# Two-layer modulated network: Fourier-convolution mixer, S5 scan, GLU and feed-forward blocks

A Trainium2 kernel in Tile, and a series of changes to it. Each change is traced through the code, then its result is given.

The kernel keeps 1024 channels as eight 128-partition tiles over 1152 tokens, worked in three chunks of 384. Products through `mm3` run on the tensor engine as three F32R matmuls on high and low parts, accumulating in six `mm` banks, while two `ax` banks serve transposes, statistics and small products. In `ffn`, `pump` advances a generator of side work; `fill` is such a generator and runs `table_steps`, which builds the S5 tables for eight groups of four batches, stores them to DRAM, and computes the 48 column blocks of `modt[1]` with `ada_block`. All semaphores and slots come from the tile framework: a tile takes a slot of its tag at its first write and frees it when its accessors are done.

## The inputs

The reference program's inputs, by name, type and shape:

~~~text
x_prompt: float32 [1, 128, 1024]
x_sample: float32 [1, 1024, 1024]
state_ssm: float32 [1, 1, 2, 64, 64, 2]
c: float32 [1, 1024]
c_ctx: float32 [1024]
w_ada: float32 [2, 1024, 6144]
b_ada: float32 [2, 6144]
norm1_g: float32 [2, 1024]
norm2_g: float32 [2, 1024]
final_g: float32 [1024]
w_in_mix: float32 [1, 1024, 2048]
w_conv: float32 [1, 3, 512]
w_out_mix: float32 [1, 1024, 1024]
ssm_lambda_re: float32 [1, 2, 64, 64]
ssm_lambda_im: float32 [1, 2, 64, 64]
ssm_log_step: float32 [1, 2, 64]
ssm_b_re: float32 [1, 2, 64, 64, 16]
ssm_b_im: float32 [1, 2, 64, 64, 16]
ssm_c_re: float32 [1, 2, 64, 16, 64]
ssm_c_im: float32 [1, 2, 64, 16, 64]
ssm_d: float32 [1, 1024]
w_glu: float32 [1, 1024, 2048]
w_ffn_in: float32 [2, 1024, 5632]
w_ffn_out: float32 [2, 2816, 1024]
~~~

## The kernel

This version passes the check below. Parts that the changes do not touch are left out, as marked.

~~~python
import math
from contextlib import ExitStack
import numpy as np
import concourse.bass as bass
import concourse.tile as tile
from concourse import mybir
from concourse.masks import make_identity
from concourse._compat import with_exitstack
F32 = mybir.dt.float32
F32R = mybir.dt.float32r
I32 = mybir.dt.int32
AF = mybir.ActivationFunctionType
OP = mybir.AluOpType
PSUM = bass.MemoryType.PSUM
DRAM = bass.MemoryType.DRAM
D = 1024
NF = D // 128
LAT = 1024
CTX = 128
TOK = LAT + CTX
CW = 384
NCH = TOK // CW
DFF = 2816
NH = DFF // 128
GRID = 64
EPS = 1e-6
T8 = 8
NC_LAT = LAT // T8
NC_CTX = CTX // T8
UW = NC_CTX + 1 + NC_LAT
W = UW + 1
LX = NC_CTX + 1
SLOT = 8 * W
def segs(ch):
    lo, hi = ch * CW, (ch + 1) * CW
    out = []
    if lo < LAT:
        out.append((lo, min(hi, LAT), 0))
    if hi > LAT:
        out.append((max(lo, LAT), hi, 1))
    return out
@with_exitstack
# ... lines 43 to 49 left out
):
    nc = tc.nc
    V, S, G, PE = nc.vector, nc.scalar, nc.gpsimd, nc.tensor
    uid = [0]
    def nm(p):
        uid[0] += 1
        return f"{p}{uid[0]}"
    const = ctx.enter_context(tc.tile_pool(name="const", bufs=1))
    dram = ctx.enter_context(tc.tile_pool(name="dram", bufs=1, space=DRAM))
    psp = ctx.enter_context(tc.tile_pool(name="psp", bufs=1, space=PSUM))
    wp = ctx.enter_context(tc.tile_pool(name="wp", bufs=2))
    xp = ctx.enter_context(tc.tile_pool(name="xp", bufs=8))
    sqp = ctx.enter_context(tc.tile_pool(name="sqp", bufs=3))
    rqp = ctx.enter_context(tc.tile_pool(name="rqp", bufs=16))
    def bank(p="mm"):
        return psp.tile([128, 512], F32, tag="mm", name=nm(p), bufs=6)
    def aux(p="ax"):
        return psp.tile([128, 512], F32, tag="ax", name=nm(p), bufs=2)
    def xtile(p="x"):
        return xp.tile([128, TOK], F32, tag="x", name=nm(p))
    ident = const.tile([128, 128], F32, name="ident")
    make_identity(nc, ident)
    ones = const.tile([128, 1], F32, name="ones")
    V.memset(ones, 1.0)
    vec_a = const.tile([128, 96], F32, name="vec_a")
    vec_b = const.tile([128, 64], F32, name="vec_b")
    modt = [const.tile([128, 48, 2], F32, name=f"modt{l}") for l in range(2)]
    scale_t = [const.tile([128, 4, 8, 2], F32, name=f"scalet{l}") for l in range(2)]
    cond = const.tile([128, 8, 32], F32, name="cond")
    sel = const.tile([128, 2], F32, name="sel")
    N1, N2, FG, WC = 0, 16, 32, 40
    NVB = 52
    def load_w(src, k0, nk, c0, ncol):
        raw = wp.tile([128, 1024], F32, tag="wraw", name=nm("wraw"))
        r3 = raw[:, :nk * ncol].rearrange("p (k c) -> p k c", k=nk)
        nc.sync.dma_start(r3, src[k0 * 128:(k0 + nk) * 128, c0:c0 + ncol].rearrange("(k p) c -> p k c", p=128))
        hi = wp.tile([128, 1024], F32R, tag="whi", name=nm("whi"))
        lo = wp.tile([128, 1024], F32R, tag="wlo", name=nm("wlo"))
        n = nk * ncol
        S.activation(hi[:, :n], raw[:, :n], AF.Copy)
        V.tensor_sub(lo[:, :n], raw[:, :n], hi[:, :n].bitcast(F32))
        return (hi[:, :n].rearrange("p (k c) -> p k c", k=nk), lo[:, :n].rearrange("p (k c) -> p k c", k=nk))
    def mm3(ps, w, wk, wc, xs, start, stop):
        wh = w[0][:, wk, wc:wc + 128]
        wl = w[1][:, wk, wc:wc + 128]
        PE.matmul(ps, wh, xs[0], start=start, stop=False)
        PE.matmul(ps, wh, xs[1], start=False, stop=False)
        PE.matmul(ps, wl, xs[0], start=False, stop=stop)
    def gemm_tile(w, wc, h, ch):
        ps = bank()
        for k in range(NF):
            mm3(ps[:, :CW], w, k, wc, h[k][ch], k == 0, k == NF - 1)
        return ps[:, :CW]
    class Pools:
        def __init__(self, hp, act, tmp, nt=4, na=24, ns=0):
            self.hp, self.act, self.tmp, self.nt, self.na, self.ns = hp, act, tmp, nt, na, ns
        def a(self, p, dt=F32):
            return self.act.tile([128, CW], dt, tag="a", name=nm(p), bufs=self.na)
        def h(self, p, dt=F32):
            return self.hp.tile([128, CW], dt, tag="h", name=nm(p), bufs=48)
        def s(self, p, dt=F32):
            return self.act.tile([128, CW], dt, tag="s", name=nm(p), bufs=self.ns) if self.ns else self.a(p, dt)
        def t(self, p):
            return self.tmp.tile([128, CW], F32, tag="tmp", name=nm(p), bufs=self.nt)
        def pair(self, p, src, lo_eng=None, alloc=None):
            alloc = alloc or self.h
            hi, lo = alloc(p + "h", F32R), alloc(p + "l", F32R)
            S.activation(hi, src, AF.Copy)
            (lo_eng or V).tensor_sub(lo, src, hi.bitcast(F32))
            return hi, lo
    def rsqrt(v, n):
        i1 = rqp.tile([128, 12], I32, tag="rq", name=nm("rq"))
        i2 = rqp.tile([128, 12], I32, tag="rq", name=nm("rq"))
        a = rqp.tile([128, 12], F32, tag="rq", name=nm("rq"))
        V.tensor_scalar(i1[:, :n], v.bitcast(I32), 1, None, op0=OP.arith_shift_right)
        V.tensor_scalar(i2[:, :n], i1[:, :n], -1.0, 1597463007.0, op0=OP.mult, op1=OP.add)
        y = i2[:, :n].bitcast(F32)
        for _ in range(3):
            V.tensor_mul(a[:, :n], y, y)
            V.scalar_tensor_tensor(a[:, :n], a[:, :n], -0.5, v, op0=OP.mult, op1=OP.mult)
            V.scalar_tensor_tensor(y, a[:, :n], 1.5, y, op0=OP.add, op1=OP.mult)
        return y
    class Norm:
        def __init__(self, P):
            self.P, self.r, self.sq = P, {}, {}
            self.ssq = [sqp.tile([128, CW], F32, tag="ssq", name=nm("ssq")) for _ in range(NCH)]
        def add(self, xt, f, ch):
            lo, hi = ch * CW, (ch + 1) * CW
            if f == 0:
                S.activation(self.ssq[ch], xt[:, lo:hi], AF.Square)
                return
            sq = self.P.s("sq")
            S.activation(sq, xt[:, lo:hi], AF.Square)
            if f < NF - 1:
                G.tensor_add(self.ssq[ch], self.ssq[ch], sq)
            else:
                self.sq[ch] = sq
        def finish(self, ch):
            ps = aux("nst")
            sq = self.sq.pop(ch)
            for j in range(3):
                for part in (self.ssq[ch], sq):
                    PE.matmul(ps[:, j:j + 1], part[:, j * 128:(j + 1) * 128], ones, start=part is not sq, stop=part is sq)
            v = rqp.tile([128, 12], F32, tag="rq", name=nm("v"))
            V.tensor_scalar(v[:, :3], ps[:, :3], 1.0 / D, EPS, op0=OP.mult, op1=OP.add)
            self.r[ch] = rsqrt(v[:, :3], 3)
        def scale(self, ch):
            return spread(self.r[ch])
    def spread(r):
        rb = aux("nrb")
        for j in range(3):
            PE.transpose(rb[:, j * 128:(j + 1) * 128], r[:, j:j + 1].to_broadcast([128, 128]), ident)
        return rb
    def modulated(P, rb, ch, xs, l, which, h):
        sc = scale_t[l]
        lo, hi = ch * CW, (ch + 1) * CW
        for f in range(NF):
            t = P.t("t")
            V.tensor_mul(t, xs[f][:, lo:hi], rb[:, :CW])
            for a, b, s in segs(ch):
                S.activation(t[:, a - lo:b - lo], t[:, a - lo:b - lo], AF.Identity,
                             scale=sc[:, which, f, s:s + 1], bias=modt[l][:, 24 * which + f, s:s + 1])
            h[f][ch] = P.pair("h", t, G if f % 2 else V)
    def newh():
        return [[None] * NCH for _ in range(NF)]
# ... lines 175 to 195 left out
    def ada_slice(P, l, s, eng=None):
        ps = aux("ada")
        for k in range(8):
            raw = P.s("araw")
            (eng or nc.sync).dma_start(raw, w_ada[l, k * 128:(k + 1) * 128, s * CW:(s + 1) * CW])
            j = k % 4
            PE.matmul(ps[32 * j:32 * j + 32, :CW], cond[:, k, :], raw, start=(k < 4), stop=(k >= 4))
        row = P.t("arow")
        S.activation(row, ps[:, :CW], AF.Copy)
        po = aux("adat")
        for i in range(3):
            PE.matmul(po[:, 2 * i:2 * i + 2], row[:, 128 * i:128 * i + 128], sel, start=True, stop=True)
        V.tensor_add(modt[l][:, 3 * s:3 * s + 3, :], po[:, :6].rearrange("p (i s) -> p i s", s=2),
                     vec_a[:, 48 * l + 3 * s:48 * l + 3 * s + 3, None].to_broadcast([128, 3, 2]))
    def ada_load(pool, l, s):
        raw = pool.tile([128, 8, 128], F32, tag="araw", name=nm("araw"), bufs=1)
        nc.scalar.dma_start(raw, w_ada[l, :, s * 128:s * 128 + 128].rearrange("(k p) c -> p k c", p=128))
        return raw
    def ada_block(P, l, s, raw):
        ps = aux("ada")
        for k in range(8):
            j = k % 4
            PE.matmul(ps[32 * j:32 * j + 32, :128], cond[:, k, :], raw[:, k, :], start=(k < 4), stop=(k >= 4))
        row = P.t("arow")[:, :128]
        S.activation(row, ps[:, :128], AF.Copy)
        po = aux("adat")
        PE.matmul(po[:, 0:2], row, sel, start=True, stop=True)
        V.tensor_scalar(modt[l][:, s, :], po[:, 0:2], vec_a[:, 48 * l + s:48 * l + s + 1], None, op0=OP.add)
    def ada_scale(l, which):
        V.tensor_scalar(scale_t[l][:, which], modt[l][:, 24 * which + 8:24 * which + 16, :], 1.0, None, op0=OP.add)
        g0 = (N1 if which == 0 else N2) + 8 * l
        V.tensor_mul(scale_t[l][:, which], scale_t[l][:, which],
                     vec_b[:, g0:g0 + 8, None].to_broadcast([128, 8, 2]))
    def gate(l, which, f, s):
        return modt[l][:, 24 * which + 16 + f, s:s + 1]
    sgn_col = const.tile([128, 1], F32, name="sgn_col")
    nc.scalar.dma_start(sgn_col, dft_edge)
    def mixer(P, big, x, h, norm2, hn):
        def bslot(p):
            return big.tile([128, TOK], F32, tag="b", name=nm(p))
        small = P.tmp.tile([128, 256], F32, tag="dsm", name="dsm", bufs=1)
        nc.scalar.dma_start(small, dft_small)
        z = []
        zps = P.tmp.tile([128, 512], F32, tag="zps", name="zps", bufs=1)
        zed = P.tmp.tile([128, 4, 2], F32, tag="zed", name="zed", bufs=1)
        s_l = 1.0 / math.sqrt(LAT * 128)
        def four_in(i):
            w = load_w(w_in_mix[0], 0, NF, 1536 + i * 128, 128)
            ft = bslot("f")
            for ch in range(NCH):
                S.activation(ft[:, ch * CW:(ch + 1) * CW], gemm_tile(w, 0, h, ch), AF.Copy)
            fo = bslot("ff")
            V.tensor_add(fo[:, 1:512], ft[:, 1:512], ft[:, 1023:512:-1])
            V.tensor_copy(fo[:, 0:513:512], ft[:, 0:513:512])
            V.memset(fo[:, 513:514], 0.0)
            V.tensor_sub(fo[:, 514:1025], ft[:, 1:512], ft[:, 1023:512:-1])
            return ft, fo
        def channel_dft(i, ft, fo):
# ... lines 254 to 267 left out
            S.activation(zed[:, i, 1:2], ps[:, 128:129], AF.Copy, scale=-s_l)
            z.append([zt[q // 3][:, (q % 3) * 128:(q % 3 + 1) * 128] for q in range(9)])
        def conv_part(i):
            wg = load_w(w_in_mix[0], 0, NF, i * 128, 128)
            wv = load_w(w_in_mix[0], 0, NF, 1024 + i * 128, 128)
            qs = []
            for ch in range(NCH):
# ... lines 275 to 279 left out
                for a, b, s in segs(ch):
# ... lines 281 to 285 left out
                    V.scalar_tensor_tensor(qv[:, :, :wd - 1], pv[:, :, 1:], vec_b[:, WC + 8 + i:WC + 9 + i],
                                           qv[:, :, :wd - 1], op0=OP.mult, op1=OP.add)
                qs.append(q)
            wo = load_w(w_in_mix[0], 0, NF, 512 + i * 128, 128)
            for ch in range(NCH):
# ... lines 291 to 301 left out
        for i in range(1, 4):
            ada_slice(P, 0, 8 + 2 * i, nc.scalar)
            cv.append(conv_part(i))
            ada_slice(P, 0, 9 + 2 * i, nc.scalar)
        ada_scale(0, 1)
        dc = [bslot("dc") for _ in range(4)]
        for half in range(2):
            for m, src in enumerate((dft_cos, dft_sin)):
                nc.scalar.dma_start(dc[2 * m + half][:, :1024].rearrange("p (k c) -> p k c", k=2),
                                    src[half * 256:(half + 1) * 256].rearrange("(k p) c -> p k c", p=128))
# ... lines 312 to 334 left out
        for ch in range(NCH):
            for o in range(NF):
                w = load_w(w_out_mix[0], 0, NF, o * 128, 128)
                update(x, o, ch, gemm_tile(w, 0, y, ch), 0, 0)
                norm2.add(x[o], o, ch)
                if ch and o == 0:
                    norm2.finish(ch - 1)
                if ch and o == 1:
                    modulated(P, norm2.scale(ch - 1), ch - 1, x, 0, 1, hn)
        norm2.finish(NCH - 1)
        modulated(P, norm2.scale(NCH - 1), NCH - 1, x, 0, 1, hn)
    def update(x, o, ch, ps, l, which):
        for a, b, s in segs(ch):
            V.scalar_tensor_tensor(x[o][:, a:b], ps[:, a - ch * CW:b - ch * CW], gate(l, which, o, s),
                                   x[o][:, a:b], op0=OP.mult, op1=OP.add)
    def ffn(P, l, x, h, norm_next, steps=None, nsteps=0, at_end=None, per_chunk=None):
        hid = {}
        done = [0.0, 0.0]
        def pump(work):
            done[0] += work
            while steps is not None and done[1] < nsteps * min(1.0, done[0] / (NH * NCH * 2 * 24 + NH * NF * NCH * 3)):
                done[1] += 1
                next(steps, None)
        def inner(j):
            wg = load_w(w_ffn_in[l], 0, NF, j * 128, 128)
            wu = load_w(w_ffn_in[l], 0, NF, DFF + j * 128, 128)
            hid[j] = []
            for ch in range(NCH):
                sg = P.t("sg")
                S.activation(sg, gemm_tile(wg, 0, h, ch), AF.Silu)
                pump(24)
                V.tensor_mul(sg, sg, gemm_tile(wu, 0, h, ch))
                hid[j].append(P.pair("hid", sg, alloc=P.a))
                pump(24)
        def outer(j0, last):
# ... lines 370 to 372 left out
            for o, ch in order:
# ... lines 374 to 377 left out
                if last:
                    norm_next.add(x[o], o, ch)
                    if ch and o == 2:
                        norm_next.finish(ch - 1)
                    if ch and o == 4 and per_chunk:
                        per_chunk(ch - 1)
                    if ch == NCH - 1 and o == NF - 1:
                        norm_next.finish(ch)
                pump(6)
            hid.pop(j0), hid.pop(j0 + 1)
        for j in range(NH):
            inner(j)
            if j >= 2 and j % 2 == 0:
                outer(j - 2, False)
        if steps is not None:
# ... lines 393 to 397 left out
    rho = const.tile([128, 64], F32, name="rho")
    e_d = dram.tile([8, 2, 128, 1024], F32, name="e_d")
    f_d = dram.tile([8, 2, 128, 1024], F32, name="f_d")
    t_d = dram.tile([8, 2, 128, 8 * W], F32, name="t_d")
    m_d = dram.tile([8, 16, T8, 8, 128], F32, name="m_d")
    u_d = dram.tile([8, 128, T8, UW], F32, name="u_d")
    yd_d = dram.tile([8, 128, T8, UW], F32, name="yd_d")
    x_d = dram.tile([8, 128, TOK], F32, name="x_d")
    def exp_poly(P, x, n):
        def t(p, dt=F32):
            return P.s(p, dt)[:, :n]
# ... lines 409 to 412 left out
        V.tensor_scalar(k, k, -12582912.0, None, op0=OP.add)
        yield
        V.scalar_tensor_tensor(r, k, -0.693359375, xc, op0=OP.mult, op1=OP.add)
        V.scalar_tensor_tensor(r, k, 2.12194440e-4, r, op0=OP.mult, op1=OP.add)
        cs = [1.0 / math.factorial(i) for i in range(8)]
        V.tensor_scalar(p, r, cs[7], None, op0=OP.mult)
        for i in range(6, 0, -1):
            V.scalar_tensor_tensor(p, p, cs[i], r, op0=OP.add, op1=OP.mult)
            if i % 3 == 1:
                yield
        V.tensor_scalar(k, k, 127.0, 8388608.0, op0=OP.add, op1=OP.mult)
        V.tensor_copy(ki, k)
        V.scalar_tensor_tensor(p, p, 1.0, ki.bitcast(F32), op0=OP.add, op1=OP.mult)
        return p
    def sincos(P, a, n):
        def t(p):
            return P.s(p)[:, :n]
# ... lines 430 to 433 left out
        for bits in (8, 8, 8):
            e = math.floor(math.log2(rest))
            q = 2.0 ** (e - bits + 1)
            parts.append(math.floor(rest / q) * q)
            rest -= parts[-1]
        parts.append(rest)
        V.tensor_scalar(k, a, 1.0 / two_pi, 12582912.0, op0=OP.mult, op1=OP.add)
        V.tensor_scalar(k, k, -12582912.0, None, op0=OP.add)
        V.scalar_tensor_tensor(r, k, -parts[0], a, op0=OP.mult, op1=OP.add)
        yield
        for q in parts[1:]:
            V.scalar_tensor_tensor(r, k, -q, r, op0=OP.mult, op1=OP.add)
        yield
        V.tensor_mul(z, r, r)
        c_s = [(-1.0) ** i / math.factorial(2 * i + 1) for i in range(9)]
        c_c = [(-1.0) ** i / math.factorial(2 * i) for i in range(10)]
        V.tensor_scalar(sn, z, c_s[8], None, op0=OP.mult)
        for i in range(7, 0, -1):
            V.scalar_tensor_tensor(sn, sn, c_s[i], z, op0=OP.add, op1=OP.mult)
            if i % 3 == 1:
                yield
        V.scalar_tensor_tensor(sn, sn, 1.0, r, op0=OP.add, op1=OP.mult)
        V.tensor_scalar(cn, z, c_c[9], None, op0=OP.mult)
        for i in range(8, 0, -1):
            V.scalar_tensor_tensor(cn, cn, c_c[i], z, op0=OP.add, op1=OP.mult)
            if i % 3 == 1:
                yield
        V.tensor_scalar(cn, cn, 1.0, None, op0=OP.add)
        return sn, cn
    def state_layout(dst0, dst1, dup):
        ps = aux("sl")
        PE.transpose(ps[:, :128], dup, ident)
        V.tensor_copy(dst0, ps[0:64, 0:64])
        V.tensor_copy(dst1, ps[64:128, 64:128])
    class Tables:
        def __init__(self, pool):
            def t(n, k):
                return pool.tile([128, k, 64], F32, name=n, bufs=1)
            self.pf = [t("pf0", 10), t("pf1", 10)]
            self.pe = [t("pe0", 8), t("pe1", 8)]
            self.t2 = [t("t20", 8), t("t21", 8)]
            self.w = [t("w0", 1), t("w1", 1)]
        def build(self, P, pool):
            def sm(p, k=1):
                return pool.tile([128, k, 64], F32, tag=p, name=nm(p), bufs=1)
            lam = []
            for i, src in enumerate((ssm_lambda_re, ssm_lambda_im)):
                dup = pool.tile([128, 128], F32, tag="dup", name=nm("dup"), bufs=2)
# ... lines 482 to 484 left out
                state_layout(lm[0:64, 0, :], lm[64:128, 0, :], dup)
                lam.append(lm)
            st = sm("st")
            for d in range(2):
                nc.scalar.dma_start(st[64 * d:64 * d + 64, 0, :],
                                    ssm_log_step[0, d:d + 1, :].to_broadcast([64, 64]))
            yield
            step = yield from exp_poly(P, st[:, 0, :], 64)
            V.tensor_scalar(lam[0], lam[0], -1e-4, None, op0=OP.min)
            ang, a4 = sm("ang", 11), sm("a4", 4)
# ... lines 495 to 498 left out
            for m in range(1, 4):
                V.tensor_scalar(a4[:, m, :], a4[:, 0, :], float(2 ** m), None, op0=OP.mult)
            yield
            pw = [sm("pw0", 9), sm("pw1", 9)]
            mag = (yield from exp_poly(P, a4.rearrange("p k g -> p (k g)"), 256)).rearrange("p (k g) -> p k g", g=64)
            V.tensor_copy(rho, mag[:, 3, :])
            V.memset(pw[0][:, 0, :], 1.0)
            V.memset(pw[1][:, 0, :], 0.0)
            yield
            for r0, r1 in ((0, 4), (4, 8), (8, 11)):
                n = (r1 - r0) * 64
                sn, cn = yield from sincos(P, ang[:, r0:r1, :].rearrange("p k g -> p (k g)"), n)
                for m in range(r0, r1):
                    s1 = sn[:, (m - r0) * 64:(m - r0 + 1) * 64]
# ... lines 513 to 516 left out
                    if m >= 3:
                        V.tensor_copy(self.t2[0][:, m - 3, :], c1)
                        V.tensor_copy(self.t2[1][:, m - 3, :], s1)
                yield
            tm = sm("tm")
            for e, i, j in ((3, 2, 1), (5, 4, 1), (6, 4, 2), (7, 4, 3)):
# ... lines 523 to 527 left out
                V.tensor_add(pw[1][:, e, :], pw[1][:, e, :], tm[:, 0, :])
                yield
            for i in range(2):
                V.memset(self.pf[i][0:64, 9, :], 0.0)
# ... lines 532 to 550 left out
            V.tensor_mul(self.w[1], self.w[1], dn)
            yield
    def cmul(dst, a, b, c, d, tmp, op):
        V.tensor_mul(dst, a, b)
        V.tensor_mul(tmp, c, d)
        V.tensor_tensor(dst, dst, tmp, op=op)
    def table_steps(P, pool, tb):
        dcol = pool.tile([64, 32], F32, name="dcol", bufs=1)
        idb = pool.tile([64, 16], F32, name="idb", bufs=1)
# ... lines 560 to 563 left out
        def wt(p):
            return pool.tile([128, CW], F32, tag="wt", name=nm(p), bufs=4)
        def fetch(f):
            raw, nat = [], []
            for i in range(2):
                br = pool.tile([128, 8, 16], F32, tag=f"br{i}", name=nm("br"), bufs=1)
                cn = P.s("cn")[:, :128]
                for d in range(2):
                    bsrc = (ssm_b_re, ssm_b_im)[i]
                    csrc = (ssm_c_re, ssm_c_im)[i]
                    nc.scalar.dma_start(br[64 * d:64 * d + 64], bsrc[0, d, 8 * f:8 * f + 8].rearrange("g p c -> p g c"))
                    nc.scalar.dma_start(cn[:, 64 * d:64 * d + 64],
                                        csrc[0, d, 8 * f:8 * f + 8].rearrange("g c p -> (g c) p"))
                raw.append(br)
                nat.append(cn)
            return raw, nat
        def prepare(f, raw, nat):
            ps = aux("ct")
            ct, bb = [], []
            for i in range(2):
                PE.transpose(ps[:, 128 * i:128 * i + 128], nat[i], ident)
            for i in range(2):
                ctt = pool.tile([128, 8, 16], F32, tag=f"ct{i}", name=nm("ct"), bufs=1)
                S.activation(ctt.rearrange("p g c -> p (g c)"), ps[:, 128 * i:128 * i + 128], AF.Copy)
                ct.append(ctt)
                bb.append(pool.tile([128, 8, 16], F32, tag=f"bb{i}", name=nm("bb"), bufs=1))
            w = [tb.w[i][:, 0, 8 * f:8 * f + 8, None].to_broadcast([128, 8, 16]) for i in range(2)]
            tmp = P.s("tb")[:, :128].rearrange("p (g c) -> p g c", c=16)
            cmul(bb[0], raw[0], w[0], raw[1], w[1], tmp, OP.subtract)
            cmul(bb[1], raw[0], w[1], raw[1], w[0], tmp, OP.add)
            return ct, bb
        def batch(f, q, ct, bb):
            g0, l0 = 8 * f + 2 * q, 2 * q
            B = [bb[i][:, l0:l0 + 2, :, None].to_broadcast([128, 2, 16, 8]) for i in range(2)]
            C = [ct[i][:, l0:l0 + 2, None, :].to_broadcast([128, 2, 10, 16]) for i in range(2)]
# ... lines 599 to 602 left out
            e = [wt("e")[:, :256].rearrange("p (g c t) -> p g c t", g=2, t=8) for _ in range(2)]
            tmp = P.s("tm")[:, :256].rearrange("p (g c t) -> p g c t", g=2, t=8)
            cmul(e[0], pe[0], B[0], pe[1], B[1], tmp, OP.subtract)
            yield
            cmul(e[1], pe[0], B[1], pe[1], B[0], tmp, OP.add)
            yield
            fx = [wt("fx")[:, :320].rearrange("p (g t c) -> p g t c", g=2, t=10) for _ in range(2)]
            tmp = P.s("tm")[:, :320].rearrange("p (g t c) -> p g t c", g=2, t=10)
            cmul(fx[0], C[0], pf[0], C[1], pf[1], tmp, OP.subtract)
            yield
            V.tensor_mul(fx[1], C[0], pf[1])
            V.tensor_mul(tmp, C[1], pf[0])
            fl = fx[1].rearrange("p g t c -> p (g t c)")
            V.scalar_tensor_tensor(fl, fl, -1.0, tmp.rearrange("p g t c -> p (g t c)"), op0=OP.mult, op1=OP.subtract)
            ps = aux("et")
            for i in range(2):
                for g in range(2):
                    PE.transpose(ps[:, 256 * i + 128 * g:256 * i + 128 * g + 128],
                                 e[i][:, g].rearrange("p c t -> p (c t)"), ident)
            for i in range(2):
                eo = P.s("eo")[:, :256]
                S.activation(eo, ps[:, 256 * i:256 * i + 256], AF.Copy)
                nc.sync.dma_start(e_d[f, i, :, l0 * 128:l0 * 128 + 256], eo)
            yield
            tt = [wt("tt")[:, :2 * W].rearrange("p (g c) -> p g c", g=2) for _ in range(2)]
            V.memset(tt[0][:, :, 0:1], 1.0)
            V.memset(tt[1][:, :, 0:1], 0.0)
            t2 = [tb.t2[i][:, :, g0:g0 + 2].rearrange("p k g -> p g k") for i in range(2)]
            for i in range(2):
                V.tensor_copy(tt[i][:, :, 1:2], t2[i][:, :, 0:1])
            def level(k):
                n = min(2 ** k, W - 2 ** k)
                o = 2 ** k
                cb = [t2[i][:, :, k:k + 1].to_broadcast([128, 2, n]) for i in range(2)]
                tmp = P.s("tm")[:, :2 * n].rearrange("p (g c) -> p g c", g=2)
                cmul(tt[0][:, :, o:o + n], tt[0][:, :, 0:n], cb[0], tt[1][:, :, 0:n], cb[1], tmp, OP.subtract)
                cmul(tt[1][:, :, o:o + n], tt[1][:, :, 0:n], cb[0], tt[0][:, :, 0:n], cb[1], tmp, OP.add)
            level(1)
            for i in range(2):
                fo = P.s("fo")[:, :256]
                S.activation(fo.rearrange("p (g c t) -> p g t c", g=2, c=16), fx[i][:, :, 1:9, :], AF.Copy)
                nc.sync.dma_start(f_d[f, i, :, l0 * 128:l0 * 128 + 256], fo)
            pk = [aux("pk"), aux("pk")]
            for d, s0 in ((0, 0), (1, 2)):
                for g in range(2):
                    for i in range(2):
                        PE.matmul(pk[d][32 * g:32 * g + 16, 0:128], bb[i][64 * d:64 * d + 64, l0 + g, :],
                                  fx[i][64 * d:64 * d + 64, g, s0:s0 + 8, :].rearrange("p t c -> p (t c)"),
                                  start=(i == 0), stop=(i == 1))
            yield
            for k in (2, 3, 4):
                level(k)
                yield
            ko = P.s("ko")
            for g in range(2):
                r = slice(32 * g, 32 * g + 16)
                S.activation(ko[r, 0:128], pk[1][r, 0:128], AF.Copy)
                S.activation(ko[r, 128:240], pk[0][r, 16:128], AF.Copy)
                V.tensor_add(ko[r, 112:128], ko[r, 112:128], pk[0][r, 0:16])
                V.scalar_tensor_tensor(ko[r, 112:128], idb[r, :], dcol[r, g0 // 2:g0 // 2 + 1], ko[r, 112:128],
                                       op0=OP.mult, op1=OP.add)
                ko4 = ko[r, 0:240].rearrange("p (l c) -> p l c", c=16)
                for t0 in (0, 3, 6):
                    nt = min(3, T8 - t0)
                    mo = P.s("mo")
                    for t in range(t0, t0 + nt):
                        S.activation(mo[r, (t - t0) * 128:(t - t0) * 128 + 128].rearrange("p (c t) -> p t c", c=16),
                                     ko4[:, 7 - t:15 - t, :], AF.Copy)
                    nc.sync.dma_start(m_d[f, :, t0:t0 + nt, l0 + g, :],
                                      mo[r, :nt * 128].rearrange("p (t n) -> p t n", t=nt))
            yield
            for k in (5, 6, 7):
                level(k)
                yield
            for i in range(2):
                nc.sync.dma_start(t_d[f, i, :, l0 * W:(l0 + 2) * W], tt[i].rearrange("p g c -> p (g c)"))
        nxt = fetch(0)
        raw, ns = ada_load(pool, 1, 0), 0
        for f in range(8):
            ct, bb = prepare(f, *nxt)
            yield
            for q in range(4):
                if q == 1 and f < 7:
                    nxt = fetch(f + 1)
                yield from batch(f, q, ct, bb)
                for _ in range(1 + q % 2):
                    ada_block(P, 1, ns, raw)
                    ns += 1
                    yield
                    if ns < 48:
                        raw = ada_load(pool, 1, ns)
    class S5In:
        def __init__(self, pool, x, norm):
            self.pool, self.x, self.norm = pool, x, norm
            self.us = [pool.tile([128, SLOT], F32, tag=tag, name=nm("u"), bufs=S5.BUFS[tag])[:, :T8 * UW]
                       .rearrange("p (t c) -> p t c", t=T8) for tag in ("D", "D", "D", "D", "re", "re", "re", "tp")]
            for f in range(NF):
                self.last = G.memset(self.us[f][:, :, NC_CTX:LX], 0.0)
        def chunk(self, ch, then=None):
            lo, hi = ch * CW, (ch + 1) * CW
            rb = self.norm.scale(ch)
            for f in range(NF):
                t = self.pool.tile([128, CW], F32, tag="t", name=nm("t"), bufs=4)
                V.tensor_mul(t, self.x[f][:, lo:hi], rb[:, :CW])
                for a, b, s in segs(ch):
# ... lines 708 to 715 left out
    class S5:
        def __init__(self, pool, x):
            self.pools, self.x = [pool], x
            self.st, self.e, self.tab, self.u, self.m, self.d0, self.zp = {}, {}, {}, {}, {}, {}, {}
            self.smask = pool.tile([128, W], F32, name="smask", bufs=1)
            G.memset(self.smask, 1.0)
            G.memset(self.smask[:, 0:1], 0.0)
            G.memset(self.smask[0:64, LX:LX + 1], 0.0)
            G.memset(self.smask[64:128, NC_LAT + 1:NC_LAT + 2], 0.0)
            for f in range(2):
                self.load_t(f)
            self.decay(0)
        def begin(self, P, pool):
            self.P = P
            self.pools.append(pool)
            self.fin = [P.tmp.tile([128, 64], F32, name=f"fin{i}", bufs=1) for i in range(2)]
            self.fz = [[P.tmp.tile([128, 1024], F32, name=f"fz{d}{i}", bufs=1) for i in range(2)] for d in range(2)]
            self.load_e(0)
        def states(self):
            P = self.P
            self.h0 = [P.tmp.tile([128, 2, 64], F32, name=f"h0{i}", bufs=1) for i in range(2)]
# ... lines 737 to 750 left out
        BUFS = {"U": 3, "T": 4, "d0": 2, "D": 4, "re": 3, "tp": 1, "yz": 4}
        def t(self, tag, p):
            return self.pools[tag in ("U", "yz")].tile([128, SLOT], F32, tag=tag, name=nm(p),
                                                                         bufs=self.BUFS[tag])
        @staticmethod
        def g3(t, w=W):
            return t[:, :8 * w].rearrange("p (g c) -> p g c", g=8)
        def load_e(self, f):
            e = []
            for i in range(2):
                et = wp.tile([128, 1024], F32, tag=("wraw", "whi")[i], name=nm("E"))
                nc.sync.dma_start(et, e_d[f, i])
                e.append(et)
            self.e[f] = e
        def load_t(self, f):
            tt = []
            for i in range(2):
                ttt = self.t("T", "T")
                nc.sync.dma_start(ttt, t_d[f, i])
                tt.append(ttt)
            self.tab[f] = tt
        def load_in(self, f):
            u = self.t("U", "U")
            nc.sync.dma_start(self.g3(u, UW), bass.AP(tensor=u_d.tensor, offset=u_d[f].offset,
                                                      ap=[[UW, 128], [16 * T8 * UW, 8], [1, UW]]))
            self.u[f] = self.g3(u, UW)
        def load_out(self, f):
            m = wp.tile([128, 1024], F32, tag="wlo", name=nm("M"))
            nc.sync.dma_start(m, m_d[f].rearrange("c t g n -> (c t) (g n)"))
            for d in range(2):
                for i in range(2):
                    nc.sync.dma_start(self.fz[d][i][64 * d:64 * d + 64], f_d[f, i, 64 * d:64 * d + 64])
            self.m[f] = m
        def decay(self, f):
            d0 = self.t("d0", "d0")
            for g in range(8):
                S.activation(self.g3(d0)[:, g, :], self.smask, AF.Copy, scale=rho[:, 8 * f + g:8 * f + g + 1])
            self.d0[f] = d0
        def front(self, f):
            u3 = self.u[f]
            e, tt = self.e.pop(f), self.tab.pop(f)
            ds = [self.t("D", "D") for _ in range(2)]
            for i in range(2):
# ... lines 794 to 806 left out
        def rot(self, tt, a, b, op_re, op_im):
            re, tmp = self.t("re", "re"), self.t("tp", "tp")
            V.tensor_mul(re, tt[0], a)
            V.tensor_mul(tmp, tt[1], b)
            V.tensor_tensor(re, re, tmp, op=op_re)
            V.tensor_mul(b, tt[0], b)
            V.tensor_mul(a, tt[1], a)
            V.tensor_tensor(b, b, a, op=op_im)
            return re, b
        def scan(self, f):
            tt, ds = self.st[f]
            d0 = self.d0.pop(f)
            r = self.rot(tt, ds[0], ds[1], OP.add, OP.subtract)
            for i in range(2):
                V.tensor_tensor_scan(r[i], d0, r[i], 0.0, op0=OP.mult, op1=OP.add)
            z = self.rot(tt, r[0], r[1], OP.subtract, OP.add)
            self.st[f] = z
        def back(self, f):
            z, u3, m = self.st.pop(f), self.u.pop(f), self.m.pop(f)
            yt = self.t("yz", "y")
            for b0, nb in ((0, 3), (3, 3), (6, 2)):
# ... lines 828 to 846 left out
        def gelu(self, f):
            zt = xtile("z")
            zv = self.g3(self.zp.pop(f), UW)
            S.activation(zt[:, :LAT].rearrange("p (t c) -> p t c", t=T8), zv[:, :, LX:], AF.Gelu_apprx_tanh)
            S.activation(zt[:, LAT:].rearrange("p (t c) -> p t c", t=T8), zv[:, :, :NC_CTX], AF.Gelu_apprx_tanh)
            return zt
        def spill(self, f):
            xs = self.t("yz", "xs")
            for a, b in ((0, LAT), (LAT, TOK)):
                G.tensor_scalar(xs[:, a:b].rearrange("p (t c) -> p t c", t=T8),
                                self.x[f][:, a:b].rearrange("p (c t) -> p t c", t=T8), 1.0, 0.0, op0=OP.mult, op1=OP.add)
            nc.gpsimd.dma_start(x_d[f], xs[:, :TOK])
        def run(self, after):
            z = []
            self.front(0)
            for f in range(NF):
# ... lines 863 to 874 left out
                if f > 1:
                    z.append(self.gelu(f - 2))
                with tc.issue_after(after.ins if hasattr(after, "ins") else after):
                    self.spill(f)
# ... lines 879 to 881 left out
    def states_out(P, fin):
        st = P.t("st")[0:64, :256].rearrange("g (d p r) -> g d p r", d=2, r=2)
        for i in range(2):
            ps = aux("fin")
            PE.transpose(ps[:64, :128], fin[i], ident)
            V.tensor_copy(st[:, :, :, i], ps[:64, :128].rearrange("g (d p) -> g d p", d=2))
        nc.sync.dma_start(new_state[0, 0].rearrange("d g p r -> g d (p r)"),
                          st.rearrange("g d p r -> g d (p r)"))
    def glu(P, z, x, norm, hn):
        for ch in range(NCH):
            for i in range(NF):
# ... lines 893 to 902 left out
                norm.add(x[i], i, ch)
                if ch and i == 0:
                    norm.finish(ch - 1)
                    modulated(P, norm.scale(ch - 1), ch - 1, x, 1, 1, hn)
        norm.finish(NCH - 1)
        modulated(P, norm.scale(NCH - 1), NCH - 1, x, 1, 1, hn)
    def final_out(P, op, norm, x, ch):
        r = norm.r[ch]
        lo = ch * CW
        for half in range(2):
# ... lines 913 to 919 left out
            for j in range(3):
                o = op.tile([128, 512], F32, tag="o", name=nm("o"))
# ... lines 922 to 934 left out
    with ExitStack() as right:
        hp = right.enter_context(tc.tile_pool(name="hp", bufs=1, side="right", reuse_waits="tile"))
        with tc.tile_pool(name="act0", bufs=1, reuse_waits="tile") as act, \
                tc.tile_pool(name="tmp0", bufs=2, reuse_waits="tile") as tmp0, tc.tile_pool(name="big0", bufs=5, reuse_waits="tile") as big0:
            P = Pools(hp, act, tmp0, 3)
            vectors(P)
            raws = []
            v9 = rqp.tile([128, 12], F32, tag="rq", name="v9")
            for i in range(9):
                r = [P.a("xr") for _ in range(3)]
                src = x_sample[0, i * 128:(i + 1) * 128, :] if i < 8 else x_prompt[0]
                for q in range(3):
                    n = min(CW, D - q * CW)
                    nc.sync.dma_start(r[q][:, :n], src[:, q * CW:q * CW + n])
                raws.append(r)
            for s in range(6):
                ada_slice(P, 0, s)
            for i in range(9):
                sq = big0.tile([128, TOK], F32, tag="b", name=nm("sq"))
# ... lines 954 to 981 left out
        with tc.tile_pool(name="act1", bufs=1, reuse_waits="tile") as act, \
                tc.tile_pool(name="tmp1", bufs=2, reuse_waits="tile") as tmp1, tc.tile_pool(name="tab", bufs=1, reuse_waits="tile") as tab:
            P = Pools(hp, act, tmp1, 3, 18, 5)
            n3 = Norm(P)
            tb = Tables(tab)
            def fill():
                with tc.tile_pool(name="tb0", bufs=5, reuse_waits="tile") as tb0:
                    yield from tb.build(P, tb0)
                with tc.tile_pool(name="wk", bufs=1, reuse_waits="tile") as wk:
                    g = table_steps(P, wk, tb)
                    yield from g
                    ada_scale(1, 0)
                    ada_scale(1, 1)
                    yield
            s5 = {}
            def at_end():
                right.pop_all().close()
                s5["big"] = right.enter_context(tc.tile_pool(name="big1", bufs=1, side="right", reuse_waits="tile"))
                s5["run"] = S5(s5["big"], x)
                s5["in"] = S5In(s5["big"], x, n3)
            def per_chunk(ch):
                s5["in"].chunk(ch)
# ... lines 1004 to 1008 left out
        with tc.tile_pool(name="big2", bufs=1, reuse_waits="tile") as big2, \
                tc.tile_pool(name="tmp2", bufs=2, reuse_waits="tile") as tmp2:
            P = Pools(None, None, tmp2)
# ... lines 1012 to 1017 left out
    with tc.tile_pool(name="hp1", bufs=1, side="right", reuse_waits="tile") as hp, \
            tc.tile_pool(name="act2", bufs=1, reuse_waits="tile") as act, tc.tile_pool(name="tmp3", bufs=2, reuse_waits="tile") as tmp3, \
            tc.tile_pool(name="outp", bufs=6, reuse_waits="tile") as outp:
        P = Pools(hp, act, tmp3)
# ... lines 1022 to 1052 left out
_INS = ['x_prompt', 'x_sample', 'state_ssm', 'c', 'c_ctx', 'w_ada', 'b_ada', 'norm1_g', 'norm2_g', 'final_g',
        'w_in_mix', 'w_conv', 'w_out_mix', 'ssm_lambda_re', 'ssm_lambda_im', 'ssm_log_step',
        'ssm_b_re', 'ssm_b_im', 'ssm_c_re', 'ssm_c_im', 'ssm_d', 'w_glu', 'w_ffn_in', 'w_ffn_out']
_OUTS = [('y_prompt', (1, 128, 1024)), ('y_sample', (1, 1024, 1024)), ('new_state', (1, 1, 2, 64, 64, 2))]
def kernel(**inputs):
    import concourse.bacc as _bacc
    from concourse.bass_utils import run_bass_kernel_spmd as _run
    nc = _bacc.Bacc("TRN2", target_bir_lowering=False, num_devices=1)
    arrays, args = {}, {}
    data = [(n, np.ascontiguousarray(inputs[n])) for n in _INS] + list(dft_constants().items())
    for name, a in data:
        arrays[f"in_{name}_dram"] = a
        args[name] = nc.dram_tensor(f"in_{name}_dram", a.shape, mybir.dt.from_np(a.dtype), kind="ExternalInput").ap()
    for name, shape in _OUTS:
        args[name] = nc.dram_tensor(f"out_{name}_dram", shape, F32, kind="ExternalOutput").ap()
# ... lines 1068 to 1072 left out
~~~

## The check

Each version is built for the chip and then run in the instruction-level simulator with its race detector on. The run must end, and the outputs must be finite and agree with the reference within bounds. A version can fail by a data race (a PSUM bank conflict among them), a semaphore race, a deadlock, NaN or inf, wrong values, a read of memory that it has not written, or a refusal by the build. The simulator fills memory that was never written with NaN and refuses most reads of bytes that still belong to an earlier tile. Tile gives a tile its slot at its first write; tiles of one tag take their slots in the order in which the code first writes them, while other ready work may be reordered; a deadlock over slots is found when the kernel is built.

## Change 1, to the kernel above

~~~diff
--- before.py
+++ after.py
@@ -216,8 +216,9 @@
         for k in range(8):
             j = k % 4
             PE.matmul(ps[32 * j:32 * j + 32, :128], cond[:, k, :], raw[:, k, :], start=(k < 4), stop=(k >= 4))
-        row = P.t("arow")[:, :128]
+        row = P.s("arow")[:, :128]
         S.activation(row, ps[:, :128], AF.Copy)
+        yield
         po = aux("adat")
         PE.matmul(po[:, 0:2], row, sel, start=True, stop=True)
         V.tensor_scalar(modt[l][:, s, :], po[:, 0:2], vec_a[:, 48 * l + s:48 * l + s + 1], None, op0=OP.add)
@@ -614,6 +615,7 @@
             V.tensor_mul(tmp, C[1], pf[0])
             fl = fx[1].rearrange("p g t c -> p (g t c)")
             V.scalar_tensor_tensor(fl, fl, -1.0, tmp.rearrange("p g t c -> p (g t c)"), op0=OP.mult, op1=OP.subtract)
+            yield
             ps = aux("et")
             for i in range(2):
                 for g in range(2):
@@ -623,7 +625,6 @@
                 eo = P.s("eo")[:, :256]
                 S.activation(eo, ps[:, 256 * i:256 * i + 256], AF.Copy)
                 nc.sync.dma_start(e_d[f, i, :, l0 * 128:l0 * 128 + 256], eo)
-            yield
             tt = [wt("tt")[:, :2 * W].rearrange("p (g c) -> p g c", g=2) for _ in range(2)]
             V.memset(tt[0][:, :, 0:1], 1.0)
             V.memset(tt[1][:, :, 0:1], 0.0)
@@ -642,6 +643,9 @@
                 fo = P.s("fo")[:, :256]
                 S.activation(fo.rearrange("p (g c t) -> p g t c", g=2, c=16), fx[i][:, :, 1:9, :], AF.Copy)
                 nc.sync.dma_start(f_d[f, i, :, l0 * 128:l0 * 128 + 256], fo)
+            yield
+            level(2)
+            yield
             pk = [aux("pk"), aux("pk")]
             for d, s0 in ((0, 0), (1, 2)):
                 for g in range(2):
@@ -649,8 +653,7 @@
                         PE.matmul(pk[d][32 * g:32 * g + 16, 0:128], bb[i][64 * d:64 * d + 64, l0 + g, :],
                                   fx[i][64 * d:64 * d + 64, g, s0:s0 + 8, :].rearrange("p t c -> p (t c)"),
                                   start=(i == 0), stop=(i == 1))
-            yield
-            for k in (2, 3, 4):
+            for k in (3, 4, 5):
                 level(k)
                 yield
             ko = P.s("ko")
@@ -670,8 +673,7 @@
                                      ko4[:, 7 - t:15 - t, :], AF.Copy)
                     nc.sync.dma_start(m_d[f, :, t0:t0 + nt, l0 + g, :],
                                       mo[r, :nt * 128].rearrange("p (t n) -> p t n", t=nt))
-            yield
-            for k in (5, 6, 7):
+            for k in (6, 7):
                 level(k)
                 yield
             for i in range(2):
@@ -684,13 +686,16 @@
             for q in range(4):
                 if q == 1 and f < 7:
                     nxt = fetch(f + 1)
-                yield from batch(f, q, ct, bb)
-                for _ in range(1 + q % 2):
-                    ada_block(P, 1, ns, raw)
-                    ns += 1
+                for i, _ in enumerate(batch(f, q, ct, bb)):
+                    if i == 0 or (i == 9 and q % 2):
+                        ada = ada_block(P, 1, ns, raw)
+                        next(ada)
+                        ns += 1
+                    elif i == 2 or (i == 11 and q % 2):
+                        next(ada, None)
+                        if ns < 48:
+                            raw = ada_load(pool, 1, ns)
                     yield
-                    if ns < 48:
-                        raw = ada_load(pool, 1, ns)
     class S5In:
         def __init__(self, pool, x, norm):
             self.pool, self.x, self.norm = pool, x, norm
~~~

The change makes `ada_block` a generator with its `row` in tag `s`, moves several yields and levels of `batch`, and runs the two halves of `ada_block` at chosen yield indices inside `batch`. Two things are to be checked: whether every started `ada_block` is resumed and `raw` reloaded before the next one starts, and whether `row` can hold its `s` slot across yields without blocking later `P.s` tiles.

The printed yields of `batch` now number eleven: after `e[0]`, `e[1]`, `fx[0]`, `fx[1]` (indices 0 to 3), after the `fo` stores (4), `level(2)` (5), levels 3 to 5 (6 to 8) and levels 6 and 7 (9, 10). For odd `q` a second `ada_block` starts at `i == 9`, but its resume and the reload of `raw` are tied to `i == 11`. The next batch rebinds `ada` at `i == 0`, so that generator never reaches its write of `modt[l][:, s, :]`.

Each `f` starts six blocks and loses columns 6f+2 and 6f+5, sixteen of 48. `ada_scale(1, 0)` reads `modt[1][:, 8:16, :]`, in which columns 8, 11 and 14 are unwritten. A second fault, the stale `raw`, gives column 3 the weights of block 2; only output values show that, after this read.

A dropped `row` has its writing activation as sole accessor, and a resumed one sees only the `tm` of `fx` follow it in tag `s`. The slots free; the unwritten columns decide.

Verdict: it reads memory that it has not written, or goes out of bounds.

Result: the version read memory that it had not written, or went out of bounds.

~~~text
RuntimeError: Attempt to read data for sbuf tensor modt1_85 (id: 11) accessed memory that's partially uninitialized
~~~

## Change 2, to the kernel above

~~~diff
--- before.py
+++ after.py
@@ -216,8 +216,9 @@
         for k in range(8):
             j = k % 4
             PE.matmul(ps[32 * j:32 * j + 32, :128], cond[:, k, :], raw[:, k, :], start=(k < 4), stop=(k >= 4))
-        row = P.t("arow")[:, :128]
+        row = P.s("arow")[:, :128]
         S.activation(row, ps[:, :128], AF.Copy)
+        yield
         po = aux("adat")
         PE.matmul(po[:, 0:2], row, sel, start=True, stop=True)
         V.tensor_scalar(modt[l][:, s, :], po[:, 0:2], vec_a[:, 48 * l + s:48 * l + s + 1], None, op0=OP.add)
@@ -614,6 +615,7 @@
             V.tensor_mul(tmp, C[1], pf[0])
             fl = fx[1].rearrange("p g t c -> p (g t c)")
             V.scalar_tensor_tensor(fl, fl, -1.0, tmp.rearrange("p g t c -> p (g t c)"), op0=OP.mult, op1=OP.subtract)
+            yield
             ps = aux("et")
             for i in range(2):
                 for g in range(2):
@@ -623,7 +625,6 @@
                 eo = P.s("eo")[:, :256]
                 S.activation(eo, ps[:, 256 * i:256 * i + 256], AF.Copy)
                 nc.sync.dma_start(e_d[f, i, :, l0 * 128:l0 * 128 + 256], eo)
-            yield
             tt = [wt("tt")[:, :2 * W].rearrange("p (g c) -> p g c", g=2) for _ in range(2)]
             V.memset(tt[0][:, :, 0:1], 1.0)
             V.memset(tt[1][:, :, 0:1], 0.0)
@@ -642,6 +643,9 @@
                 fo = P.s("fo")[:, :256]
                 S.activation(fo.rearrange("p (g c t) -> p g t c", g=2, c=16), fx[i][:, :, 1:9, :], AF.Copy)
                 nc.sync.dma_start(f_d[f, i, :, l0 * 128:l0 * 128 + 256], fo)
+            yield
+            level(2)
+            yield
             pk = [aux("pk"), aux("pk")]
             for d, s0 in ((0, 0), (1, 2)):
                 for g in range(2):
@@ -649,8 +653,7 @@
                         PE.matmul(pk[d][32 * g:32 * g + 16, 0:128], bb[i][64 * d:64 * d + 64, l0 + g, :],
                                   fx[i][64 * d:64 * d + 64, g, s0:s0 + 8, :].rearrange("p t c -> p (t c)"),
                                   start=(i == 0), stop=(i == 1))
-            yield
-            for k in (2, 3, 4):
+            for k in (3, 4, 5):
                 level(k)
                 yield
             ko = P.s("ko")
@@ -670,27 +673,30 @@
                                      ko4[:, 7 - t:15 - t, :], AF.Copy)
                     nc.sync.dma_start(m_d[f, :, t0:t0 + nt, l0 + g, :],
                                       mo[r, :nt * 128].rearrange("p (t n) -> p t n", t=nt))
-            yield
-            for k in (5, 6, 7):
+            for k in (6, 7):
                 level(k)
                 yield
             for i in range(2):
                 nc.sync.dma_start(t_d[f, i, :, l0 * W:(l0 + 2) * W], tt[i].rearrange("p g c -> p (g c)"))
         nxt = fetch(0)
-        raw, ns = ada_load(pool, 1, 0), 0
+        raw, ns, ada = ada_load(pool, 1, 0), 0, []
         for f in range(8):
             ct, bb = prepare(f, *nxt)
             yield
             for q in range(4):
                 if q == 1 and f < 7:
                     nxt = fetch(f + 1)
-                yield from batch(f, q, ct, bb)
-                for _ in range(1 + q % 2):
-                    ada_block(P, 1, ns, raw)
-                    ns += 1
+                for i, _ in enumerate(batch(f, q, ct, bb)):
+                    if ada and i in (0, 2):
+                        next(ada.pop(), None)
+                    if i == 0 or (i == 9 and q % 2):
+                        ada.append(ada_block(P, 1, ns, raw))
+                        next(ada[0])
+                        ns += 1
+                        if ns < 48:
+                            raw = ada_load(pool, 1, ns)
                     yield
-                    if ns < 48:
-                        raw = ada_load(pool, 1, ns)
+        next(ada.pop(), None)
     class S5In:
         def __init__(self, pool, x, norm):
             self.pool, self.x, self.norm = pool, x, norm
~~~

The change splits `ada_block` into a two-step generator with `row` in tag `s`, reorders yields and levels in `batch`, and keeps the pending generator in the list `ada`, across batches if need be. Two things are to be checked: whether `row` can keep its `s` slot across yields without blocking later `P.s` tiles, and whether every `ada_block` is resumed so that `modt[1]` is complete before `ada_scale`.

`Pools(hp, act, tmp1, 3, 18, 5)` gives tag `s` five slots. From `i == 0` to `i == 2`, the only `P.s` tile after `row` is the `tm` of `fx`; with the `tm` of `e` and the two `cn` tiles of `fetch`, five are live. From `i == 9` to the next batch's `i == 0` come the `tm` of `level(7)`, `tb` if `prepare` intervenes, and the `tm` of `e`. `prepare` transposes both `cn` before `tb`, and each scratch tile is finished by its own `cmul`, so none needs `row` released. Index 9 follows `level(6)`, after `ko` has read both `pk` tiles, so the `ax` order does not close a circle.

A block started at `i == 0` is resumed at `i == 2`, one started at `i == 9` at the following `i == 0`, and block 47 by the closing `next(ada.pop(), None)`. Six blocks per `f` make 48. `raw` is read only in the first half, so reloading there is ordered. `fill` calls `ada_scale` after `yield from g`, with every column written. Levels 1 to 7 still run once each, in order.

Verdict: it passes the check.

Result: the version passed the check.

## Change 3, on top of change 2

~~~diff
--- before.py
+++ after.py
@@ -653,7 +653,8 @@
                         PE.matmul(pk[d][32 * g:32 * g + 16, 0:128], bb[i][64 * d:64 * d + 64, l0 + g, :],
                                   fx[i][64 * d:64 * d + 64, g, s0:s0 + 8, :].rearrange("p t c -> p (t c)"),
                                   start=(i == 0), stop=(i == 1))
-            for k in (3, 4, 5):
+            yield
+            for k in (2, 3, 4):
                 level(k)
                 yield
             ko = P.s("ko")
~~~

The change adds a yield after the `pk` matmuls in `batch` and makes the loop that follows run levels 2, 3 and 4 instead of 3, 4 and 5. Two things are to be checked: whether the `ada_block` started at `i == 9` can get its `ax` slot without waiting on work ordered behind it, and whether every column of `tt` is written before a later `level` or the `t_d` store reads it.

With the added yield, printed index 6 follows the `pk` matmuls and indices 7, 8, 9 follow levels 2, 3, 4. In the version it starts from, index 9 came after `level(6)`; here it stands before `ko = P.s("ko")`. At `f = 0`, `q = 1` the second `ada_block` therefore asks for `aux("ada")` while `pk[0]` and `pk[1]` hold both `ax` slots.

Those slots free only after the copies of `pk` into `ko`. `ko` is in tag `s`, and `row = P.s("arow")` precedes it there in code order, so `ko` cannot be first written before `row`, even with free `s` slots. `row` is first written by the activation that reads `ps`, whose matmuls wait for an `ax` slot. The circle is `ada` to `pk` to `ko` to `row` to `ada`. The reload of the single `araw` buffer stalls behind the same matmuls.

The levels are now 1, 2, 2, 3, 4, 6, 7, so columns 32 to 63 of `tt` are never written, and `level(6)` reads columns 0 to 63. That second fault needs a run; the slot circle is met first, at build.

Verdict: it deadlocks.

Result: the version deadlocked.

~~~text
DeadlockException: Deadlock detected!
Tile br1158_6373 (needed by I-6375, InstDMACopy from kernel.py::575) is waiting for a slot of tag 'br0' of pool 'wk' (bufs=1); all of that tag's slots are held by br930_5065.
Tile br1160_6379 (needed by I-6381, InstDMACopy from kernel.py::575) is waiting for a slot of tag 'br1' of pool 'wk' (bufs=1); all of that tag's slots are held by br932_5071.
Tile bb1094_6026 (needed by I-6031, InstTensorTensor from kernel.py::555) is waiting for a slot of tag 'bb0' of pool 'wk' (bufs=1); all of that tag's slots are held by bb870_4741.
Tile bb1096_6029 (needed by I-6034, InstTensorTensor from kernel.py::555) is waiting for a slot of tag 'bb1' of pool 'wk' (bufs=1); all of that tag's slots are held by bb872_4744.
[cut]
~~~

## Change 4, to the kernel above

~~~diff
--- before.py
+++ after.py
@@ -649,8 +649,7 @@
                         PE.matmul(pk[d][32 * g:32 * g + 16, 0:128], bb[i][64 * d:64 * d + 64, l0 + g, :],
                                   fx[i][64 * d:64 * d + 64, g, s0:s0 + 8, :].rearrange("p t c -> p (t c)"),
                                   start=(i == 0), stop=(i == 1))
-            yield
-            for k in (2, 3, 4):
+            for k in (3, 4, 5):
                 level(k)
                 yield
             ko = P.s("ko")
@@ -670,14 +669,13 @@
                                      ko4[:, 7 - t:15 - t, :], AF.Copy)
                     nc.sync.dma_start(m_d[f, :, t0:t0 + nt, l0 + g, :],
                                       mo[r, :nt * 128].rearrange("p (t n) -> p t n", t=nt))
-            yield
-            for k in (5, 6, 7):
+            for k in (6, 7):
                 level(k)
                 yield
             for i in range(2):
                 nc.sync.dma_start(t_d[f, i, :, l0 * W:(l0 + 2) * W], tt[i].rearrange("p g c -> p (g c)"))
         nxt = fetch(0)
-        raw, ns = ada_load(pool, 1, 0), 0
+        raw, ns, ada = ada_load(pool, 1, 0), 0, []
         for f in range(8):
             ct, bb = prepare(f, *nxt)
             yield
~~~

The change removes two yields from `batch`, makes its two level loops run 3, 4, 5 and 6, 7, and binds an empty list `ada` in `table_steps`. Two things are to be checked: whether the `pk` tiles can hold both `ax` slots until `ko` is filled without blocking another `aux` tile, and whether every column of `tt` is written before a later `level` or the `t_d` store reads it.

Between the `pk` matmuls and `ko = P.s("ko")` stand `level(3)`, `level(4)` and `level(5)`, whose only new tile is a `P.s("tm")`. The calls of `ada_block` still come after `yield from batch(f, q, ct, bb)` is exhausted, and `row` still comes from `P.t`. No `aux` tile of the batch is requested while `pk` holds both slots, so that place holds. The list `ada` is unused.

The memsets and copies fill columns 0 and 1 of `tt`, and `level(1)` fills 2 and 3. `level(k)` writes from column `2 ** k` and reads columns 0 to n-1. The loops now run 3, 4, 5, 6, 7, so columns 4 to 7, the work of `level(2)`, stay unwritten. `level(3)` has n = 8, and its first multiply reads `tt[0][:, :, 0:n]`, columns 0 to 7.

Tag `wt` has four slots, filled by two `e` and two `fx` tiles. `fx` is still needed by the `pk` matmuls, so `tt[0]` and `tt[1]` reuse the slots of `e`. The unwritten columns are bytes still belonging to `e`, and the read is refused. A chip would compute wrong table entries from them.

Verdict: it reads memory that it has not written, or goes out of bounds.

Result: the version read memory that it had not written, or went out of bounds.

~~~text
RuntimeError: Attempt to read data for sbuf tensor tt893_4831 (id: 734) accessed memory that's potentially conflicting with
  - e874_4752 (line 565, id: 718)
~~~

## Change 5, on top of change 2

~~~diff
--- before.py
+++ after.py
@@ -696,7 +696,6 @@
                         if ns < 48:
                             raw = ada_load(pool, 1, ns)
                     yield
-        next(ada.pop(), None)
     class S5In:
         def __init__(self, pool, x, norm):
             self.pool, self.x, self.norm = pool, x, norm
~~~

The change deletes the `next(ada.pop(), None)` that follows the loop over `f` at the end of `table_steps`. Two things are to be checked: whether every column of `modt[1]` is written before `ada_scale` and `gate` lead to its being read, and whether the `s` slot of the last `row` is released for whatever `P.s` tile comes after it.

In `ada_block`, the write of `modt[l][:, s, :]` stands after the `yield`, so a block writes its column only when resumed. The version it starts from resumes at `i in (0, 2)`: a block started at `i == 0` finishes at 2, and one started at `i == 9` finishes at index 0 of the next batch. Six blocks per `f` number 0 to 47, and block 47 starts at `i == 9` of `f = 7`, `q = 3`. No batch follows, so without the deleted line its second half never executes.

`ada_scale` for layer 1 reads columns 8 to 15 and 32 to 39, which are all written. `gate(l, which, f, s)` returns column `24 * which + 16 + f`; `gate(1, 1, 7, s)` is 24 + 16 + 7 = 47. `update` hands that column to `V.scalar_tensor_tensor` as the multiplier of `ps` in the update of `x[7]`, a read made wholly of unwritten memory.

The last `row` is accessed only by its writing activation once the `po` matmul is gone. Its release depends on that activation alone, so one of the five `s` slots returns and no later `P.s` tile is blocked.

Verdict: it reads memory that it has not written, or goes out of bounds.

Result: the version read memory that it had not written, or went out of bounds.

~~~text
RuntimeError: Attempt to read data for sbuf tensor modt1_85 (id: 11) accessed memory that's uninitialized
~~~
